# A change to a kernel

A Trainium2 kernel in raw Bass. Each change is traced through the code before it is run; then its result is given, and at the end why.

## The inputs

From the reference program:

~~~python
D_MODEL = 1024
BATCH = 1
SEQ = 256
DEPTH = 1
MEM_LEN = 256
MLA_NOPE = 128
MLA_ROPE = 64
MLA_V = 128
MLA_HEADS = D_MODEL // MLA_V
MLA_KV_RANK = 256
GLA_HEADS = 4
GLA_DK = D_MODEL // 2 // GLA_HEADS
GLA_DV = D_MODEL // GLA_HEADS
GLA_GATE_RANK = 16
GLA_GATE_NORMALIZER = 16.0
GLA_CHUNK = 64
MEM_HEADS = 4
MEM_DQK = 64
MEM_DV = D_MODEL // MEM_HEADS
N_BRANCHES = 3
D_FF = 4 * D_MODEL
ATTN_BLOCK = 128
ROPE_THETA = 10000.0
EPS = 1e-6
IN_SPLITS = (
    MLA_HEADS * (MLA_NOPE + MLA_ROPE),
    MLA_KV_RANK,
    MLA_ROPE,
    GLA_HEADS * GLA_DK,
    GLA_HEADS * GLA_DK,
    GLA_HEADS * GLA_DV,
    GLA_GATE_RANK,
    GLA_HEADS * GLA_DV,
    MEM_HEADS * MEM_DQK,
    N_BRANCHES * D_MODEL,
)
D_IN = sum(IN_SPLITS)
SSM_WIDTH = D_MODEL
SSM_GROUP = 16
SSM_GROUPS = SSM_WIDTH // SSM_GROUP
SSM_STATE = 64
SSM_CHUNK = 128
DT_MIN = 1e-3
DT_MAX = 1e-1
HEAD_DIM = 64
HEADS_PER_GROUP = D_MODEL // 128
DILATED_GROUPS = ((128, 1), (512, 4), (2048, 16))
def setup_inputs(seed=0):
    out = dict(first_inputs(seed))
    for name, value in second_inputs(seed + 1).items():
        if name != "x":
            out[name + "_2"] = value
    return out
def setup_inputs(seed=0):
    import zlib
    import numpy as np
    out = dict(_drawn_inputs(seed))
    spreads = {}
    factors = {'g_mix': 4.056,
     'b_gate': 8.0,
     'g_ckv': 8.0,
     'g_q_nope': 8.0,
     'g_k_nope': 8.0,
     'g_q_rope': 8.0,
     'g_k_rope': 8.0,
     'b_gla_gate': 8.0,
     'g_gla_out': 8.0,
     'g_mem': 8.0,
     'g_q_mem': 8.0,
     'g_k_mem': 8.0,
     'g_ffn': 3.342,
     'norm_w_2': 8.0,
     'lam_re_2': 64.0,
     'lam_im_2': 64.0,
     'log_dt_2': 64.0,
     'b_re_2': 64.0,
     'b_im_2': 64.0,
     'c_re_2': 64.0,
     'c_im_2': 64.0,
     'q_norm_w_2': 8.0,
     'k_norm_w_2': 8.0}
    for name, (base, spread) in spreads.items():
        noise = np.random.default_rng([zlib.crc32(name.encode()), seed]).standard_normal(out[name].shape)
        drawn = base * np.exp(spread * noise) if base else spread * noise
        out[name] = __import__('jax').numpy.asarray(drawn.astype(out[name].dtype))
    for name, factor in factors.items():
        out[name] = (out[name] * factor).astype(out[name].dtype)
    return out
~~~

## The kernel

This version passes the check below. Parts that the changes do not touch are left out, as marked.

~~~python
from contextlib import ExitStack
import concourse.bass as bass
from concourse import mybir
import numpy as np
F32 = mybir.dt.float32
I32 = mybir.dt.int32
ACT = mybir.ActivationFunctionType
ALU = mybir.AluOpType
AX = mybir.AxisListType
P = 128
SEQ = 256
TT = SEQ // P
DM = 1024
KD = DM // P
EPS = 1e-6
MH, NOPE, ROPE, DV = 8, 128, 64, 128
QW = NOPE + ROPE
RANK = 256
GH, GK, GV, GR = 4, 128, 256, 16
EH, EQ, EV = 4, 64, 256
FF = 4 * DM
C_Q = 0
C_CKV = MH * QW
C_GQ = C_CKV + RANK + ROPE
C_GK = C_GQ + GH * GK
C_GV = C_GK + GH * GK
C_GA = C_GV + GH * GV
C_GR = C_GA + GR
# ... lines 29 to 44 left out
RING = 3
# ... lines 46 to 53 left out
for _name, _n in (("g_mix", 8), ("g_mem", 8), ("g_ffn", 8), ("norm_w_2", 8), ("g_ckv", 2), ("g_q_nope", 1),
                  ("g_k_nope", 1), ("b_gla_gate", 4), ("d_skip_2", 8)):
    COLS[_name] = (sum(n for _, n in COLS.values()), _n)
NCOLS = sum(n for _, n in COLS.values())
GAINS = (("g_q_rope", 64), ("g_k_rope", 64), ("g_q_mem", 64), ("g_k_mem", 64), ("g_gla_out", 256),
         ("q_norm_w_2", 192), ("k_norm_w_2", 192))
LEVELS = (64, 32, 16, 8, 4, 2, 1)
T_LANE = 44
# ... lines 62 to 78 stand in the diff
    j += [(f"dv{g}", "w_in_2", C_DVV + DW * g, DW) for g in range(NDIL)]
    j += [(f"zs{i}", "w_in_2", C_ZS + 512 * i, 512) for i in range(2)]
    j += [("za", "w_in_2", C_ZA, DW)]
    j += [(f"dq{g}", "w_in_2", C_DQ + DW * g, DW) for g in range(NDIL)]
# ... lines 83 to 87 left out
    j += [(f"so{i}", "w_ssm_out_2", 512 * i, 512) for i in range(2)]
    j += [(f"wp{i}", "w_o_2", 512 * i, 512) for i in range(2)]
    out += [(n, n, w, 0, DW if w == "w_attn_out_2" else DM, c, m) for n, w, c, m in j]
    return out
# ... lines 92 to 97 stand in the diff
             ("wp0", "wp1"))
# ... lines 99 to 104 stand in the diff
        HALVES += [(_job[0], 0), (_job[0], 1)]
    elif _job[0] == _pair[0]:
# ... lines 107 to 113 stand in the diff
    "x_in0": "first tile of x", "x_in1": "second tile of x", "mem_in": "the memory", "ident_in": "the identity",
    "rows_in": "parameters that become columns", "consts_in": "gains, positions and the gate's weight", "masks_in": "masks and levels",
    "bgate0": "bias of the even gates", "bgate1": "bias of the odd gates", "ssm_in": "state space parameters",
    "weights0": "weights in slot 0", "weights1": "weights in slot 1", "weights2": "weights in slot 2",
    "stored": "tiles of the result in DRAM",
    "half_done": "TensorE: halves of jobs", "taken_act": "ScalarE: outputs out of PSUM", "taken_dve": "outputs out of PSUM",
# ... lines 120 to 125 stand in the diff
    "k_rows": "keys without rotation", "m_rows": "memory attention's queries, then keys",
    "dqk_rows": "one group's queries or keys of the dilated attention",
    "angle": "reduced rotary angles", "rope_ready": "ScalarE: cosines and sines",
    "mla_scores": "heads", "mla_exp": "heads", "mem_scores": "heads", "mem_exp": "heads", "dil_scores": "heads",
    "dil_exp": "heads", "dil_norm": "heads whose probabilities are divided by their sum",
    "gate_ln": "ScalarE: ln(1 + exp(-|x|)) of the forget gates", "silu_sig": "ScalarE: sigmoids of a tile's output gates",
    "silu_done": "a tile's output gates times their sigmoids", "level_diff": "exponents of a level",
    "level_exp": "ScalarE: decays of a level", "level_ready": "decayed queries and keys of a level",
    "amat": "lanes of the products within a tile",
# ... lines 135 to 143 left out
    "u_ready": "state space inputs, even and odd steps stacked", "u2_ready": "halves of those stacks",
    "h_ready": "halves of two tiles of states", "ssm_ready": "TensorE: tiles of state space outputs",
    "ssm_taken": "those tiles out of PSUM", "z_silu": "gates times their sigmoids",
    "gelu_z": "argument of the gelu's sigmoid", "gelu_sig": "ScalarE: that sigmoid", "gelu_ready": "halves of the gelu",
    "yss": "halves of the gated state space output",
    "m_sum": "a tile's half of the gated sum", "result": "a tile's half of the result",
}
def done(name, half):
    return HALVES.index((name, half)) + 1
# ... lines 153 to 158 stand in the diff
    return ("taken_dve" if by_dve else "taken_act",
            sum(o not in own and (o in BY_DVE) == by_dve for o in OUTS[:OUTS.index(name) + 1]))
def build(nc, d, out):
    with ExitStack() as ctx:
        def sb(name, shape, dt=F32):
            return ctx.enter_context(nc.sbuf_tensor(name, shape, dt))
        sems = {name: ctx.enter_context(nc.semaphore(name)) for name in SEMAPHORES}
        def sem(name):
            return sems[name]
# ... lines 168 to 172 left out
        ring = sb("ring", [P, RING, KD * 512])
        hT = sb("hT", [P, KD, SEQ])
# ... lines 175 to 181 left out
        AR = 33700
        arena = sb("arena", [P, AR])
        gain, at = {}, 0
# ... lines 185 to 198 left out
        a1 = Place()
        mem_tok = a1(2048); o_mla = mem_tok
        memT = a1(2048)
        q_tok = a1(3072)
        vg, mq_tok, mk_tok = q_tok[:, 0:2048], q_tok[:, 2048:2560], q_tok[:, 2560:3072]
# ... lines 204 to 206 left out
        qpT = a1(1024)
        kmT, qmT = qpT[:, 0:512], qpT[:, 512:1024]
        knT = a1(2048); o_mem = knT
        kpeT = a1(256)
        kpe = a1(256)
        ckv = a1(640)
        ckvT = a1(512)
        qgT, kgT, bT, dec = a1(1024), a1(1024), a1(1024), a1(1024)
# ... lines 215 to 220 stand in the diff
        aT = a1(256)
        wgate = a1(512)
        junk = a1(1024)
# ... lines 224 to 229 stand in the diff
        cc = a2(4096); srow, cnat = cc[:, 0:1536], cc[:, 1536:3584]
        m0 = a2(256)
        lane = a2(12 * ST)
        ff_at = a2.at
# ... lines 234 to 244 left out
        za = a3(1024)
# ... lines 246 to 264 left out
        pair = [ctx.enter_context(nc.psum_tensor(f"pair{i}", [P, 1024], F32)) for i in range(2)]
        bank = {k: [ctx.enter_context(nc.psum_tensor(f"{k}{i}", [P, 512], F32)) for i in range(2)]
                for k in ("turned", "score")}
        m0_bank = bank["score"][0]
        first, second = (pair[(OUTS.index("up6") + i) % 2] for i in range(2))
        product = {1: bank["turned"][0][:, :], 2: first[:, 0:512], 3: first[:, 512:1024], 4: bank["score"][1][:, :], 5: second[:, 0:512],
                   6: second[:, 512:1024], 7: bank["score"][0][:, :]}
        def quarters(g):
            r = hup[:, 1024 * g:1024 * g + 1024].rearrange("p (k t) -> p k t", t=SEQ)
            slot = STREAMED.index(JOB[f"down{g}"]) % RING
            w = ring[:, slot, :].rearrange("p (k n) -> p k n", n=DM)
            rows = [r[:, 0:2, 0:P], r[:, 2:4, 0:P], r[:, 0:2, P:SEQ], r[:, 2:4, P:SEQ]]
            weights = [w[:, 0:2, 0:512], w[:, 0:2, 512:DM], w[:, 2:4, 0:512], w[:, 2:4, 512:DM]]
# ... lines 278 to 283 stand in the diff
            def rows_of(names):
                for name in names:
                    a, n = COLS[name]
                    sp.dma_start(prow[a:a + n, :], d[name].rearrange("o (a b) -> (o a) b", b=P)).then_inc(sem("rows_in"), 16)
            sp.dma_start(xres[:, 0, :], d["x"][0, 0:P, :]).then_inc(sem("x_in0"), 16)
            sp.dma_start(xres[:, 1, :], d["x"][0, P:2 * P, :]).then_inc(sem("x_in1"), 16)
            rows_of(list(COLS)[4:])
            for n, j in enumerate(STREAMED):
                name, _, w, r0, rows, c0, cols = JOBS[j]
                slot = n % RING
                if n == 2:
# ... lines 295 to 301 stand in the diff
            for t in range(TT):
                for i in range(2):
                    sp.wait_ge(sem("result"), 2 * t + i + 1)
                    sp.dma_start(out[0, P * t:P * t + P, 512 * i:512 * i + 512],
                                 xres[:, t, 512 * i:512 * i + 512]).then_inc(sem("stored"), 16)
            sp.wait_ge(sem("stored"), 64)
        @block.gpsimd
        def _(pool):
            count = [0]
            def link(ins):
                count[0] += 1
                ins.then_inc(sem("pool_step"), 1)
                pool.wait_ge(sem("pool_step"), count[0])
# ... lines 315 to 320 left out
            pool.dma_start(wgate[0:GR, :], d["w_gla_gate"][0]).then_inc(sem("consts_in"), 16)
            for name, w in GAINS:
                src = d[name].rearrange("o a b -> o (a b)") if len(d[name].shape) == 3 else d[name]
                pool.dma_start(gain[name], src.to_broadcast([P, w])).then_inc(sem("consts_in"), 16)
            pool.dma_start(masks[:, :, :], d["c_masks"]).then_inc(sem("masks_in"), 16)
            pool.dma_start(levels.rearrange("p (l n) -> p l n", n=32), d["c_levels"]).then_inc(sem("masks_in"), 16)
            for n, i in enumerate(GATES):
                if n >= 2:
                    pool.wait_ge(sem("taken_dve"), taken(f"gate{GATES[n - 2]}")[1])
                pool.dma_start(bgate[:, 512 * (n % 2):512 * (n % 2) + 512],
                               d["b_gate"][:, 512 * i:512 * i + 512].to_broadcast([P, 512])).then_inc(sem(f"bgate{n % 2}"), 16)
            pool.wait_ge(sem("residual"), taken("wo1")[1])
# ... lines 333 to 351 left out
        def _(act):
            n_turn, count, squared = [0], [0], {}
            def link(ins):
                count[0] += 1
                ins.then_inc(sem("act_step"), 1)
                act.wait_ge(sem("act_step"), count[0])
            def arrived(name, half=1):
                act.wait_ge(sem("half_done"), done(LAST_JOB[name], half))
                return pair[OUTS.index(name) % 2]
            def take(name, dst, func=ACT.Copy, scale=1.0, cols=512):
                for t in range(TT):
                    p = arrived(name, 1 if name in SPLIT_TOKENS else t)
                    ins = act.activation(dst(t), p[:, 512 * t:512 * t + cols], func, scale=scale)
                ins.then_inc(sem("taken_act"), 1)
            def turned(dst, n, scale=None, rows=P):
# ... lines 367 to 369 left out
                src = bank["turned"][i % 2][0:rows, 0:n]
                if scale is None:
                    act.activation(dst, src, ACT.Copy).then_inc(sem("turned_taken"), 1)
                else:
# ... lines 374 to 376 left out
                    ins.then_inc(sem("turned_taken"), 1)
# ... lines 378 to 381 left out
            def row_norm(t, src, lo, name, sink):
                act.activation(sink, src, ACT.Square, accum_out=st[:, 280 + lo // 2 + t:281 + lo // 2 + t]).then_inc(sem(name + "_ss"), 1)
                squared[name] = squared.get(name, 0) + 1
                act.wait_ge(sem(name + "_ss"), squared[name])
            def turned_rows(t, dst, gain_name=None):
                for g in range(2):
                    i = n_turn[0]
                    n_turn[0] += 1
                    act.wait_ge(sem("turned_ready"), i + 1)
                    src = bank["turned"][i % 2][:, :].rearrange("p (k n) -> p k n", n=P)
                    if gain_name is None:
                        ins = act.activation(dst[:, 4 * g:4 * g + 4, P * t:P * t + P], src, ACT.Copy)
                    else:
                        for k in range(4):
                            ins = act.activation(dst[:, 4 * g + k, P * t:P * t + P], src[:, k, :], ACT.Copy,
# ... lines 397 to 402 stand in the diff
                act.wait_ge(sem(f"x_in{t}"), 16)
                row_norm(t, xres[:, t, :], 0, "x", junk)
            turned(pcol[:, :], NCOLS)
            act.wait_ge(sem("turned_taken"), 1)
            for t in range(TT):
                turned_rows(t, hT, "g_mix")
            act.wait_ge(sem("mem_in"), 16)
            for t in range(TT):
# ... lines 411 to 445 stand in the diff
                for k, (a, w, t) in enumerate(parts):
                    s = (soft if tag != "dil" else dsoft)
                    half = (512 if tag != "dil" else 1152) * (n % 2)
                    ins = act.activation(s[:, half + a:half + a + w], s[:, half + a:half + a + w], ACT.Exp,
# ... lines 450 to 461 stand in the diff
                if h == 7:
                    take("mq", lambda t: mq3[:, t, :], cols=256)
                if h == 9:
                    take("mk", lambda t: mk3[:, t, :], cols=256)
                if 1 <= h <= MH:
                    turned(softT[:, 512 * ((h - 1) % 2):512 * ((h - 1) % 2) + 384], 384)
                if h < MH:
                    exps("mla", h, ((0, 128, 0), (128, 256, 1)))
            for t in range(TT):
                if t:
                    act.wait_ge(sem("silu_done"), t)
                act.activation(junk, rg3[:, t, :], ACT.Sigmoid).then_inc(sem("silu_sig"), 1)
# ... lines 474 to 477 left out
            def gate_sigmoid(n, half=None):
# ... lines 479 to 482 left out
                else:
                    act.wait_ge(sem("taken_dve"), taken(f"gate{GATES[n]}")[1])
                act.activation(g, g, ACT.Sigmoid).then_inc(sem("gate_sig"), 1)
            def level_exp(lv):
                act.wait_ge(sem("level_diff"), lv + 1)
                act.activation(dec, dec, ACT.Exp, scale=1.0 / 16.0).then_inc(sem("level_exp"), 1)
# ... lines 489 to 508 left out
            R = srow[0:ST, :].rearrange("p (k n) -> p k n", n=128)
# ... lines 510 to 556 left out
            for n in range(6):
# ... lines 558 to 570 left out
                if n == 2:
                    for i in range(2):
                        act.wait_ge(sem("gelu_z"), i + 1)
                        act.activation(gz[:, 1024 * i:1024 * i + 1024], gz[:, 1024 * i:1024 * i + 1024], ACT.Sigmoid,
                                       scale=1.5957691216057308).then_inc(sem("gelu_sig"), 1)
# ... lines 576 to 592 left out
        def _(dve):
            count, n_score, own = [0], [0], {}
            def link(ins):
                count[0] += 1
                ins.then_inc(sem("dve_step"), 1)
                dve.wait_ge(sem("dve_step"), count[0])
# ... lines 599 to 601 left out
            def mark(ins, name):
                own[name] = own.get(name, 0) + 1
                ins.then_inc(sem(name), 1)
                dve.wait_ge(sem(name), own[name])
            def arrived(name, half=1):
                dve.wait_ge(sem("half_done"), done(LAST_JOB[name], half))
# ... lines 608 to 613 left out
            def tt(o, a, b, op):
                return dve.tensor_tensor(o, a, b, op)
# ... lines 616 to 626 left out
            def row_norm(t, src, dst, lo, name):
                own[name + "_s"] = own.get(name + "_s", 0) + 1
                dve.wait_ge(sem(name + "_ss"), own[name + "_s"])
# ... lines 630 to 632 left out
                mark(dve.tensor_scalar(dst, src, st[:, a + 1:a + 2], None, ALU.mult), name + "_rows")
            def reduce_angle(x, k, rows):
                link(dve.tensor_scalar(k, x, 1.0 / (2 * np.pi), ROUND, ALU.mult, ALU.add))
                link(dve.tensor_scalar(k, k, -ROUND, None, ALU.add))
                for part in (TWO_PI_A, TWO_PI_B, TWO_PI_C):
                    link(dve.scalar_tensor_tensor(x, k, -part, x, ALU.mult, ALU.add))
                link(dve.tensor_scalar(x, x, PI_IN, -PI_IN, ALU.min, ALU.max))
# ... lines 640 to 650 stand in the diff
            for t in range(TT):
# ... lines 652 to 657 stand in the diff
                link(tt(qdec[:, 0:320], ck[:, t, :], ck[:, t, :], ALU.mult))
                link(dve.tensor_reduce(st[:, 284 + t:285 + t], qdec[:, 0:RANK], AX.X, ALU.add))
                link(dve.tensor_reduce(st[:, 286 + t:287 + t], qdec[:, RANK:RANK + ROPE], AX.X, ALU.add))
            mean(st[:, 8:10], st[:, 284:286], RANK)
            mean(st[:, 10:12], st[:, 286:288], ROPE)
            inverse_root(8, 4)
            for t in range(TT):
                mark(dve.tensor_scalar(ck[:, t, 0:RANK], ck[:, t, 0:RANK], st[:, 12 + t:13 + t], None, ALU.mult), "ckv_rows")
# ... lines 666 to 669 left out
            kp = kpe.rearrange("p (t c) -> p t c", c=2 * ROPE)
# ... lines 671 to 674 left out
            step(tt(tmp[1], x2, sin_a, ALU.mult))
            step(tt(tmp[2], x1, sin_a, ALU.mult))
            link(tt(tmp[3], x2, cos_a, ALU.mult))
# ... lines 678 to 683 stand in the diff
                ins = tt(b4[:, 2 * i:2 * i + 2, :], p[:, 512 * i:512 * i + 512].rearrange("p (h s) -> p h s", s=SEQ),
                         bc(col("b_gla_gate", 2 * i, 2).unsqueeze(2), [P, 2, SEQ]), ALU.add)
            mark(ins, "taken_dve")
            dve.wait_ge(sem("gate_ln"), 1)
            link(dve.scalar_tensor_tensor(dec, bT, 0.0, dec, ALU.min, ALU.subtract))
# ... lines 689 to 691 left out
            dve.wait_ge(sem("taken_act"), taken("q2")[1])
            for t in range(TT):
                qt = q_tok[:, MH * QW * t:MH * QW * (t + 1)]
                link(tt(knT[:, 0:1536], qt, qt, ALU.mult))
                s3 = knT[:, 0:1536].rearrange("p (h c) -> p h c", c=QW)
# ... lines 697 to 707 left out
            cosb = bc(cos_a.unsqueeze(2), [P, TT, MH, 32])
            sinb = bc(sin_a.unsqueeze(2), [P, TT, MH, 32])
# ... lines 710 to 712 left out
            step(tt(tmp[1], x2, sinb, ALU.mult))
            step(tt(tmp[2], x1, sinb, ALU.mult))
            link(tt(tmp[3], x2, cosb, ALU.mult))
# ... lines 716 to 721 stand in the diff
            link(tt(knT.rearrange("p (g c) -> p g c", c=NOPE), kn, kn, ALU.mult))
            link(dve.tensor_reduce(st[:, 80:96], knT.rearrange("p (g c) -> p g c", c=NOPE), AX.X, ALU.add))
# ... lines 724 to 729 stand in the diff
                return ins
            def minus(n, name):
                c = 340 + 2 * (n % 4)
# ... lines 733 to 735 left out
            def attend(name, n, dst):
# ... lines 737 to 759 left out
            dve.wait_ge(sem("taken_act"), taken("mk")[1])
# ... lines 761 to 810 left out
            for i in range(9):
# ... lines 812 to 826 left out
                elif i == 2:
                    src = p[:, 0:256].rearrange("p (b n) -> p b n", n=32)
                    link(dve.tensor_copy(am3[0:32, :, 32:64], src[0:32]))
                    taken_score(dve.tensor_copy(am3[64:96, :, 96:128], src[64:96]))
                else:
                    k = i - 3 if i else 5
                    mask = bc(lv3[:, k:k + 1, :], [P, 8, 32])
                    src = p[:, 0:256].rearrange("p (b n) -> p b n", n=32)
# ... lines 835 to 891 left out
            R = srow[0:ST, :].rearrange("p (k n) -> p k n", n=128)
            lr, li, mag, cosr, sinr, kk, fre, fim, den, t1, t2 = (R[:, i, :] for i in (0, 1, 3, 4, 5, 6, 7, 8, 9, 10, 11))
# ... lines 894 to 916 left out
            dve.wait_ge(sem("turned_taken"), T_LANE)
# ... lines 918 to 956 left out
            dve.wait_ge(sem("turned_taken"), T_C)
# ... lines 958 to 976 left out
            def ff(i):
                dve.wait_ge(sem("taken_act"), taken(f"up{i}")[1])
                u = hup[:, 1024 * i:1024 * i + 1024]
                mark(tt(u, u, u, ALU.mult), "ff_ready")
            def mix(g):
                (a11, a12, a21, a22), (b11, b12, b21, b22), (s1, s2, s3, s4), (t2, t3, t4) = quarters(g)
                if g >= 2:
                    dve.wait_ge(sem("half_done"), done(f"down{g - 2}", 1))
# ... lines 985 to 989 left out
                dve.wait_ge(sem(f"weights{n % RING}"), 16 * (n // RING + 1))
# ... lines 991 to 998 left out
            dve.wait_ge(sem("turned_taken"), T_B)
# ... lines 1000 to 1023 left out
            dve.wait_ge(sem("half_done"), done("down7", 1))
            mark(tt(x[1][0], product[4], x[1][0], ALU.add), "residual")
            row_norm(1, xres[:, 1, :], xn3[:, DM:2 * DM], 0, "x")
            def z_silu(z):
                dve.wait_ge(sem("taken_act"), taken(z)[1])
                x = za if z == "za" else zs[:, 1024 * int(z[2]):1024 * int(z[2]) + 1024]
                mark(tt(x, x, raw, ALU.mult), "z_silu")
            def dqk(n):
                g = n % 3
                name, gn = (f"dq{g}", "q_norm_w_2") if n < 3 else (f"dk{g}", "k_norm_w_2")
                dve.wait_ge(sem("taken_act"), taken(name)[1])
# ... lines 1035 to 1052 left out
            for i in range(2):
                dve.wait_ge(sem("taken_act"), taken(f"us{i}")[1])
# ... lines 1055 to 1135 left out
            dve.wait_ge(sem("taken_act"), taken("glu0")[1])
            mark(tt(yssT[:, 0:1024], sig_glu[:, 0:1024], gz[:, 0:1024], ALU.mult), "yss")
            dve.wait_ge(sem("taken_act"), taken("glu1")[1])
# ... lines 1139 to 1141 left out
            s3 = asig.rearrange("p (t c) -> p t c", c=DM)
# ... lines 1143 to 1161 left out
        def _(pe):
# ... lines 1163 to 1170 left out
            def turn(name, blocks):
                b = unit("turned")
                a = 0
                for x in blocks:
                    rows = x.shape[0]
# ... lines 1176 to 1179 left out
            def is_turned(name):
                pe.wait_ge(sem("turned_taken"), turned_at[name])
            def matmuls(name, half):
                j = JOB[name]
                _, o, w, r0, rows, c0, cols = JOBS[j]
# ... lines 1185 to 1212 left out
            finished = [0]
            def half_job(name, half, sub=0, of=1):
                j = JOB[name]
                o = JOBS[j][1]
                if half == 0 and sub == 0:
                    if JOBS[j][2]:
                        n = STREAMED.index(j)
                        pe.wait_ge(sem(f"weights{n % RING}"), 16 * (n // RING + 1))
                    i = OUTS.index(o)
                    if i >= 2 and FIRST_JOB[o] == name:
                        by, v = taken(OUTS[i - 2])
                        pe.wait_ge(sem(by), v)
                mm = matmuls(name, half)
                n = len(mm)
                lo, hi = n * sub // of, n * (sub + 1) // of
                for o_, s, m, a, b in mm[lo:hi]:
                    ins = pe.matmul(o_, s, m, start=a, stop=b)
                if sub == of - 1:
                    assert HALVES[finished[0]] == (name, half), (HALVES[finished[0]], name, half)
                    finished[0] += 1
                    ins.then_inc(sem("half_done"), 1)
            def part(name, q):
                half_job(name, q // 2, q % 2, 2)
            def job(name):
                half_job(name, 0)
                half_job(name, 1)
            def fill(names, i, n):
                for q in range(n * i, n * i + n):
                    if q < 4 * len(names):
                        part(names[q // 4], q % 4)
            def turn_rows(name, x, t):
                for g in range(2):
                    turn(name, [x[:, DM * t + P * k:DM * t + P * k + P] for k in range(4 * g, 4 * g + 4)])
# ... lines 1246 to 1251 stand in the diff
            pe.wait_ge(sem("x_rows"), 1)
            turn_rows("x first", xn1, 0)
            pe.wait_ge(sem("x_rows"), 2)
            turn_rows("x", xn1, 1)
            is_turned("x first")
# ... lines 1257 to 1281 stand in the diff
            q16 = q_tok.rearrange("p (t h c) -> p t h c", t=TT, c=QW)
            k16 = kv_tok.rearrange("p (t h c) -> p t h c", t=TT, c=NOPE + DV)
            def turn_heads(name, x, g):
                turn(name, [x[:, t, h, 0:NOPE] for h in (2 * g, 2 * g + 1) for t in range(TT)])
# ... lines 1286 to 1308 stand in the diff
                    b = unit("score")
                    r = slice(64 * (h % 2), 64 * (h % 2) + 64)
                    for t in range(TT):
                        w = P * (t + 1)
                        o = b[:, P * t:P * t + w]
                        pe.matmul(o, qnT[:, SEQ * h + P * t:SEQ * h + P * t + P], knT[:, SEQ * h:SEQ * h + w], start=True, stop=False)
                        ins = pe.matmul(o, qpT[r, SEQ * (h // 2) + P * t:SEQ * (h // 2) + P * t + P], kpeT[r, 0:w], start=False, stop=True)
# ... lines 1316 to 1338 left out
            vg3 = vg.rearrange("p (t c) -> p t c", c=DM)
            for i in range(9):
# ... lines 1341 to 1352 left out
                if 2 <= i < EH + 2:
                    h = i - 2
                    is_turned(f"mem{h}")
                    pe.wait_ge(sem("taken_act"), taken("mv1")[1])
# ... lines 1357 to 1370 left out
                else:
                    w, blocks = {1: (64, ((0, 0, 64),)), 2: (32, ((0, 0, 32), (64, 64, 96)))}.get(
# ... lines 1373 to 1416 left out
            R = srow[0:ST, :].rearrange("p (k n) -> p k n", n=128)
# ... lines 1418 to 1441 left out
            def multiply(q, g):
                (a11, a12, _, a22), (b11, b12, b21, b22), (s1, s2, s3, s4), (t2, t3, t4) = quarters(g)
                rows, weights = {1: (a11, b11), 2: (a12, b21), 3: (s4, b22), 4: (a22, t4), 5: (s1, b12), 6: (s2, t2), 7: (s3, t3)}[q]
# ... lines 1445 to 1448 left out
            def multiplied(ins, g):
                assert HALVES[finished[0]] == (f"down{g}", 1)
                finished[0] += 1
                ins.then_inc(sem("half_done"), 1)
            pe.wait_ge(sem("turned_taken"), n_unit["turned"])
            pe.wait_ge(sem("m0_taken"), 1)
            for g in range(6):
                n = STREAMED.index(JOB[f"down{g}"])
                pe.wait_ge(sem("ff_ready"), g + 1)
                pe.wait_ge(sem(f"weights{n % RING}"), 16 * (n // RING + 1))
                multiply(1, g)
                if g == 0:
                    by, v = taken("up7")
                    pe.wait_ge(sem(by), v)
# ... lines 1463 to 1472 left out
            pe.wait_ge(sem(f"weights{n % RING}"), 16 * (n // RING + 1))
# ... lines 1474 to 1482 left out
            pe.wait_ge(sem(f"weights{n % RING}"), 16 * (n // RING + 1))
# ... lines 1484 to 1533 left out
            pe.wait_ge(sem("turned_taken"), n_unit["turned"])
# ... lines 1535 to 1668 left out
~~~

## The check

Each version is built for the chip and then run in the instruction-level simulator with its race detector on. The run must end, and the outputs must be finite and agree with the reference within bounds. A version can fail by a data race, a semaphore race, a deadlock, NaN or inf, wrong values, a read of memory that it has not written, or a refusal by the build. The simulator fills memory that was never written with NaN and refuses most reads of bytes that still belong to an earlier tile. The race detector takes semaphore waits and drains, with what follows from them, as order. Queue order serves between TensorE's matmuls and transposes, except in the row-tile case below; on another engine it does not order a compute instruction's write after an earlier compute instruction's read, whatever the distance. It also counts as data races, when nothing orders them, two engines on one PSUM bank and 32-partition quadrant, reads included; two matmuls from different row tiles of one tiling mode into one bank and quadrant; and two Pool instructions in which different Q7 cores both read or both write the same 16 partitions, the cores being counted from each operand's start partition. A wait on an engine's compute instruction covers its earlier compute instructions. Most reads of SBUF or PSUM bytes last written under another tensor's name are refused, padding included.

## Change 1, to the kernel above

~~~diff
--- before.py
+++ after.py
@@ -62,17 +62,19 @@
 T_C = T_LANE + 4
 T_B = T_C + 8
 def jobs_table():
-    j = [("ckv", "w_in", C_CKV, RANK + ROPE), ("gq", "w_in", C_GQ, 512), ("gk", "w_in", C_GK, 512),
-         ("ga", "w_in", C_GA, GR), ("q0", "w_in", C_Q, 512), ("gg", None, 0, 0)]
-    j += [(f"q{i}", "w_in", C_Q + 512 * i, 512) for i in (1, 2)]
-    j += [(f"kv{i}", "w_ukv", 512 * i, 512) for i in range(4)]
-    j += [(f"gv{i}", "w_in", C_GV + 512 * i, 512) for i in range(2)]
-    j += [(f"gr{i}", "w_in", C_GR + 512 * i, 512) for i in range(2)]
+    def halves(g, c0):
+        return [(f"g{g}{'xy'[i]}", f"g{g}{'ab'[i]}", "w_in", 512 * i, 512, c0, DM) for i in range(2)]
+    out = [("ckv", "ckv", "w_in", 0, DM, C_CKV, RANK + ROPE)] + halves(0, C_GQ)
+    out += [("ga", "ga", "w_in", 0, DM, C_GA, GR)] + halves(1, C_Q)
+    out += [("gg", "gg", None, 0, DM, 0, 0), ("q2", "q2", "w_in", 0, DM, C_Q + 1024, 512)]
+    out += [(f"kv{i}", f"kv{i}", "w_ukv", 0, RANK, 512 * i, 512) for i in range(4)]
+    out += halves(2, C_GV)
+    j = [(f"gr{i}", "w_in", C_GR + 512 * i, 512) for i in range(2)]
     j += [("mq", "w_in", C_MQ, 256), ("mk", "w_mem_kv", 0, 256)]
     j += [(f"mv{i}", "w_mem_kv", 256 + 512 * i, 512) for i in range(2)]
     j += [(f"gate{i}", "w_in", C_GATE + 512 * i, 512) for i in (0, 1, 4, 5, 2, 3)]
     j += [(f"wo{i}", "w_o", 512 * i, 512) for i in range(2)]
-    out = [(n, n, w, 0, RANK if w == "w_ukv" else DM, c, m) for n, w, c, m in j]
+    out += [(n, n, w, 0, DM, c, m) for n, w, c, m in j]
     out += [(f"up{i}", f"up{i}", "w_up", 0, DM, 512 * i, 512) for i in range(8)]
     out += [(f"down{g}", "down", "w_down", 512 * g, 512, 0, DM) for g in range(8)]
     j = [(f"us{i}", "w_in_2", C_US + 512 * i, 512) for i in range(2)]
@@ -92,6 +94,7 @@
 JOBS = jobs_table()
 JOB = {job[0]: n for n, job in enumerate(JOBS)}
 OUTS = list(dict.fromkeys(job[1] for job in JOBS if job[1] != "down"))
+GROUPS = [f"g{i}" for i in range(3)]
 LAST_JOB = {job[1]: job[0] for job in JOBS}
 FIRST_JOB = {job[1]: job[0] for job in reversed(JOBS)}
 BY_TOKENS = (("gate2", "gate3"), ("wo0", "wo1"), ("up0", "up1"), ("us0", "us1"), ("so0", "so1"),
@@ -99,6 +102,8 @@
 HALVES = []
 for _job in JOBS:
     _pair = next((x for x in BY_TOKENS if _job[0] in x), None)
+    if _job[1][:-1] in GROUPS:
+        continue
     if _job[1] == "down":
         HALVES.append((_job[0], 1))
     elif _pair is None:
@@ -107,7 +112,7 @@
         HALVES += [(_n, _t) for _t in range(2) for _n in _pair]
 BY_DVE = {"gg", "wo0", "wo1", "so0", "so1", "ao0", "ao1", "wp0", "wp1"} | {f"gate{i}" for i in range(6)}
 SPLIT_TOKENS = ("up0", "up1", "us0", "us1")
-CHANNEL_MAJOR = {"gq", "gk", "ga", "us0", "us1", "zs0", "zs1", "za", "glu0", "glu1"} | {f"up{i}" for i in range(8)}
+CHANNEL_MAJOR = {"ga", "us0", "us1", "zs0", "zs1", "za", "glu0", "glu1"} | {f"up{i}" for i in range(8)}
 STREAMED = [n for n, job in enumerate(JOBS) if job[2]]
 GATES = (0, 1, 4, 5, 2, 3)
 SEMAPHORES = {
@@ -120,6 +125,9 @@
     "turned_ready": "TensorE: groups of transposes", "turned_taken": "ScalarE: groups of transposes out of PSUM",
     "score_ready": "TensorE: banks of scores, values or states", "score_taken": "those banks out of PSUM",
     "act_step": "ScalarE's own", "dve_step": "VectorE's own", "pool_step": "GpSimd's own",
+    "group_product": "TensorE: products of the groups of seven, in order", "group_act": "ScalarE: Q1 and Q5 copied, first block out",
+    "group_rows": "sums of a group's rows", "group_sums": "sums of a group's weights: T1, T3, T2, T4",
+    "group_z": "Q5 less Q7 out of PSUM", "first_out": "Q6 and the second block out of PSUM", "last_out": "the third block out of PSUM",
     "one_ready": "the column of ones", "x_ss": "squares of a tile of x", "mem_ss": "squares of a tile of the memory",
     "x_rows": "normalised tiles of x", "mem_rows": "normalised tiles of the memory", "ckv_rows": "tiles of the latent",
     "kpe_rows": "rotated key, twice", "q_rows": "queries without rotation", "qpe_rows": "rotated queries",
@@ -153,6 +161,8 @@
 def taken(name):
     own = {"wo0": ("residual", 3), "wo1": ("residual", 4),
            "gate2": ("gate_in", 3), "gate3": ("gate_in", 4)}
+    for i, g in enumerate(GROUPS):
+        own[g + "a"], own[g + "b"] = ("first_out", i + 1), ("last_out", i + 1)
     if name in own:
         return own[name]
     by_dve = name in BY_DVE
@@ -215,6 +225,7 @@
         qdec, kdec = a1(1024), a1(1024)
         amat = a1(1024); qpe = amat
         across = a1(512)
+        r_at = a1.at
         r_gla = a1(2048); xn1 = r_gla
         soft = a1(1024)
         softT = a1(1024)
@@ -224,6 +235,9 @@
         levels = a1(192)
         adiag = a1(256)
         bgate = a1(1024)
+        copied_q1, copied_q5, sum_z, sum_v = a1(512), junk[:, 0:512], across, junk[:, 512:1024]
+        sum_t2, sum_t3 = r_gla, arena[:, r_at + 2048:r_at + 4096]
+        sum_rows = [knT, mem_tok, mem_tok]
         a2 = Place()
         cs = a2(ST * 2 * CH)
         bt = a2(4096); tmp_cs = bt
@@ -278,6 +292,15 @@
             s = [x.rearrange("p (k t) -> p k t", t=P) for x in rmix[g % 2]]
             t = [x.rearrange("p (k n) -> p k n", n=512) for x in wmix[g % 2]]
             return rows, weights, s, t
+        def group(i):
+            a, b = (pair[OUTS.index(f"g{i}{x}") % 2] for x in "ab")
+            h = {1: a[:, 0:512], 3: a[:, 512:1024], 2: b[:, 0:512], 4: b[:, 512:1024]}
+            w = [ring[:, STREAMED.index(JOB[f"g{i}{x}"]) % RING, :].rearrange("p (k n) -> p k n", n=DM) for x in "xy"]
+            b11, b12, b21, b22 = (x[:, :, 512 * n:512 * n + 512] for x in w for n in range(2))
+            t2, t3 = (x.rearrange("p (k n) -> p k n", n=512) for x in (sum_t2, sum_t3))
+            s1, s3, s2, s4 = (sum_rows[i][:, 512 * n:512 * n + 512].rearrange("p (k t) -> p k t", t=P) for n in range(4))
+            a11, a12, a21, a22 = (hT[:, k:k + 4, P * t:P * t + P] for t in range(2) for k in (0, 4))
+            return h, (a11, a12, a21, a22), (b11, b12, b21, b22), (s1, s2, s3, s4), (t2, t3)
         block = ctx.enter_context(nc.Block())
         @block.sync
         def _(sp):
@@ -295,7 +318,11 @@
                     sp.dma_start(mem_tok.rearrange("p (t c) -> p t c", c=DM),
                                  d["mem"][0].rearrange("(t p) c -> p t c", p=P)).then_inc(sem("mem_in"), 16)
                 if n >= RING:
-                    sp.wait_ge(sem("half_done"), done(JOBS[STREAMED[n - RING]][0], 1))
+                    before = JOBS[STREAMED[n - RING]][0]
+                    if before[:-1] in GROUPS:
+                        sp.wait_ge(sem("group_product"), 7 * GROUPS.index(before[:-1]) + (4 if before[-1] == "x" else 7))
+                    else:
+                        sp.wait_ge(sem("half_done"), done(before, 1))
                 dst = ring[:, slot, 0:rows // P * cols].rearrange("p (k n) -> p k n", n=cols)
                 src = d[w][0, r0:r0 + rows, c0:c0 + cols].rearrange("(k p) n -> p k n", p=P)
                 sp.dma_start(dst, src).then_inc(sem(f"weights{slot}"), 16)
@@ -397,6 +424,17 @@
                                                  scale=col(gain_name, 4 * g + k))
                     ins.then_inc(sem("turned_taken"), 1)
             memT3 = memT.rearrange("p (k n) -> p k n", n=SEQ)
+            def group_copy(i, q):
+                act.wait_ge(sem("group_product"), 7 * i + (1, 2)[q == 5])
+                if i:
+                    act.wait_ge(sem("first_out"), i)
+                act.activation((copied_q1, copied_q5)[q == 5], group(i)[0][1 if q == 1 else 3], ACT.Copy).then_inc(sem("group_act"), 1)
+            def group_first(i, dst, scale=1.0):
+                act.wait_ge(sem("group_product"), 7 * i + 3)
+                src = group(i)[0][1]
+                if len(dst.shape) == 3:
+                    src = src.rearrange("p (c t) -> p c t", t=P)
+                act.activation(dst, src, ACT.Copy, scale=scale).then_inc(sem("group_act"), 1)
             act.wait_ge(sem("one_ready"), 1)
             act.activation(st[:, 398:399], st[:, 399:400], ACT.Square)
             for t in range(TT):
@@ -411,35 +449,43 @@
                 row_norm(t, mem_tok[:, DM * t:DM * t + DM], 4, "mem", junk)
             ck = ckv.rearrange("p (t c) -> p t c", c=RANK + ROPE)
             take("ckv", lambda t: ck[:, t, :], cols=RANK + ROPE)
-            for t in range(TT):
-                turned_rows(t, memT3, "g_mem")
+            group_copy(0, 1)
+            turned_rows(0, memT3, "g_mem")
+            group_copy(0, 5)
+            qg3, kg3 = (x.rearrange("p (c s) -> p c s", s=SEQ) for x in (qgT, kgT))
+            group_first(0, qg3[:, :, 0:P], GK ** -0.5)
+            turned_rows(1, memT3, "g_mem")
             act.wait_ge(sem("angle"), 1)
             link(act.activation(rope[:, 1, :, :], rope[:, 1, :, :], ACT.Sin))
             act.activation(rope[:, 0, :, :], rope[:, 0, :, :], ACT.Sin).then_inc(sem("rope_ready"), 1)
-            take("gq", lambda t: qgT[:, 512 * t:512 * t + 512], scale=GK ** -0.5)
-            take("gk", lambda t: kgT[:, 512 * t:512 * t + 512])
+            act.wait_ge(sem("last_out"), 1)
+            act.activation(qg3[:, :, P:SEQ], qg3[:, :, P:SEQ], ACT.Copy, scale=GK ** -0.5)
             p = arrived("ga")
             act.activation(aT[0:GR, :], p[0:GR, 0:SEQ], ACT.Copy).then_inc(sem("taken_act"), 1)
             q3 = q_tok.rearrange("p (t c) -> p t c", c=MH * QW)
-            take("q0", lambda t: q3[:, t, 0:512])
+            group_copy(1, 1)
             turned(ckvT, 512, [col("g_ckv", 0), col("g_ckv", 1)])
             turned(kpeT, 256)
+            group_copy(1, 5)
+            group_first(1, q3[:, 0, 0:512])
             act.wait_ge(sem("taken_dve"), taken("gg")[1])
             link(act.activation(dec, bT, ACT.Abs))
             link(act.activation(dec, dec, ACT.Exp, scale=-1.0))
             act.activation(dec, dec, ACT.Ln, bias=1.0).then_inc(sem("gate_ln"), 1)
-            for i in (1, 2):
-                take(f"q{i}", lambda t: q3[:, t, 512 * i:512 * i + 512])
+            take("q2", lambda t: q3[:, t, 1024:1536])
             k3 = kv_tok.rearrange("p (t c) -> p t c", c=MH * (NOPE + DV))
             for i in range(4):
                 take(f"kv{i}", lambda t: k3[:, t, 512 * i:512 * i + 512])
             for g in range(4):
                 turned(qnT[:, 512 * g:512 * g + 512], 512, [col("g_q_nope")])
+            vg3 = vg.rearrange("p (t c) -> p t c", c=DM)
+            group_copy(2, 1)
             for g in range(2):
                 turned(qpT[:, 512 * g:512 * g + 512], 512)
+            group_copy(2, 5)
+            group_first(2, vg3[:, 0, 0:512])
             for g in range(4):
                 turned(knT[:, 512 * g:512 * g + 512], 512, [col("g_k_nope")])
-            vg3 = vg.rearrange("p (t c) -> p t c", c=DM)
             rg3 = r_gla.rearrange("p (t c) -> p t c", c=DM)
             def exps(tag, n, parts):
                 act.wait_ge(sem(tag + "_scores"), n + 1)
@@ -450,12 +496,9 @@
                                          bias=st[:, 340 + 2 * (n % 4) + t:341 + 2 * (n % 4) + t],
                                          accum_out=st[:, 350 + 2 * (n % 4) + t:351 + 2 * (n % 4) + t])
                 ins.then_inc(sem(tag + "_exp"), 1)
-            take("gv0", lambda t: vg3[:, t, 0:512])
             mq3 = mq_tok.rearrange("p (t c) -> p t c", c=EH * EQ)
             mk3 = mk_tok.rearrange("p (t c) -> p t c", c=EH * EQ)
             for h in range(MH + 2):
-                if h == 1:
-                    take("gv1", lambda t: vg3[:, t, 512:1024])
                 if h in (3, 5):
                     i = (h - 3) // 2
                     take(f"gr{i}", lambda t: rg3[:, t, 512 * i:512 * i + 512])
@@ -640,11 +683,61 @@
                 link(dve.tensor_scalar(k, x, -1.0, None, ALU.mult))
                 link(tt(k, k, x, ALU.min))
                 return dve.tensor_scalar(k, k, np.pi / 2, None, ALU.add)
+            def group_rows(i):
+                _, (a11, a12, a21, a22), _, (s1, s2, s3, s4), _ = group(i)
+                mark(tt(s1, a21, a22, ALU.subtract), "group_rows")
+                mark(tt(s3, a11, a21, ALU.subtract), "group_rows")
+                link(tt(s2, s3, a22, ALU.add))
+                mark(tt(s4, a12, s2, ALU.subtract), "group_rows")
+            def weights_in(name):
+                n = STREAMED.index(JOB[name])
+                dve.wait_ge(sem(f"weights{n % RING}"), 16 * (n // RING + 1))
+            def group_t1(i):
+                _, _, (b11, b12, _, _), _, (t2, _) = group(i)
+                weights_in(f"g{i}x")
+                if i:
+                    dve.wait_ge(sem("group_product"), 7 * i - 1)
+                mark(tt(t2, b11, b12, ALU.add), "group_sums")
+            def group_t3(i):
+                _, _, (_, b12, _, b22), _, (_, t3) = group(i)
+                weights_in(f"g{i}y")
+                if i:
+                    dve.wait_ge(sem("group_product"), 7 * i - 3)
+                mark(tt(t3, b12, b22, ALU.add), "group_sums")
+            def group_t2(i):
+                _, _, (_, _, _, b22), _, (t2, _) = group(i)
+                dve.wait_ge(sem("group_product"), 7 * i + 2)
+                mark(tt(t2, t2, b22, ALU.add), "group_sums")
+            def group_z(i):
+                dve.wait_ge(sem("group_product"), 7 * i + 4)
+                dve.wait_ge(sem("group_act"), 3 * i + 2)
+                mark(tt(sum_z, copied_q5, group(i)[0][4], ALU.subtract), "group_z")
+            def group_t4(i):
+                _, _, (_, _, b21, b22), _, (t2, _) = group(i)
+                dve.wait_ge(sem("group_product"), 7 * i + 5)
+                mark(tt(b22, t2, b21, ALU.add), "group_sums")
+            def blocks(x, dst):
+                return x.rearrange("p (c t) -> p c t", t=P) if len(dst.shape) == 3 else x
+            def group_middle(i, c12, c22):
+                h = group(i)[0]
+                dve.wait_ge(sem("group_product"), 7 * i + 6)
+                dve.wait_ge(sem("group_act"), 3 * i + 3)
+                link(tt(sum_v, h[2], copied_q1, ALU.subtract))
+                mark(tt(c12, blocks(h[3], c12), blocks(sum_v, c12), ALU.add), "first_out")
+                link(tt(c22, blocks(sum_z, c22), blocks(sum_v, c22), ALU.add))
+            def group_last(i, c21):
+                dve.wait_ge(sem("group_product"), 7 * i + 7)
+                mark(tt(c21, blocks(group(i)[0][4], c21), blocks(sum_v, c21), ALU.subtract), "last_out")
             mark(dve.memset(st[:, 399:400], 1.0), "one_ready")
             for t in range(TT):
                 row_norm(t, xres[:, t, :], xn1[:, DM * t:DM * t + DM], 0, "x")
+            dve.wait_ge(sem("turned_taken"), 5)
+            group_rows(0)
+            group_t1(0)
             for t in range(TT):
                 row_norm(t, mem_tok[:, DM * t:DM * t + DM], mem_tok[:, DM * t:DM * t + DM], 4, "mem")
+            group_t3(0)
+            group_t2(0)
             dve.wait_ge(sem("consts_in"), 16 * (6 + len(GAINS)))
             link(dve.tensor_copy(posf[:, :], posi[:, :]))
             ang, turns = rope[:, 1, :, :], rope[:, 0, :, :]
@@ -652,6 +745,14 @@
                 link(dve.tensor_scalar(ang[:, t, 0:32], inv[:, 0:32], posf[:, t:t + 1], None, ALU.mult))
                 link(dve.tensor_scalar(ang[:, t, 32:40], inv[:, 32:40], posf[:, TT + t:TT + t + 1], None, ALU.mult))
             mark(reduce_angle(ang, turns, P), "angle")
+            group_z(0)
+            dve.wait_ge(sem("turned_taken"), 9)
+            group_rows(1)
+            group_t4(0)
+            qg3, kg3 = (x.rearrange("p (c s) -> p c s", s=SEQ) for x in (qgT, kgT))
+            group_middle(0, kg3[:, :, 0:P], kg3[:, :, P:SEQ])
+            group_t1(1)
+            group_last(0, qg3[:, :, P:SEQ])
             dve.wait_ge(sem("taken_act"), taken("ckv")[1])
             ck = ckv.rearrange("p (t c) -> p t c", c=RANK + ROPE)
             for t in range(TT):
@@ -678,6 +779,13 @@
             for i in range(2):
                 link(tt(kp[:, :, 64 * i:64 * i + 32], tmp[0], tmp[1], ALU.subtract))
                 mark(tt(kp[:, :, 64 * i + 32:64 * i + 64], tmp[2], tmp[3], ALU.add), "kpe_rows")
+            qt3 = q_tok.rearrange("p (t c) -> p t c", c=MH * QW)
+            group_t3(1)
+            group_t2(1)
+            group_z(1)
+            group_t4(1)
+            group_middle(1, qt3[:, 0, 512:1024], qt3[:, 1, 512:1024])
+            group_last(1, qt3[:, 1, 0:512])
             p = arrived("gg")
             b4 = bT.rearrange("p (h s) -> p h s", s=SEQ)
             for i in range(2):
@@ -716,6 +824,7 @@
             qp4 = qpe.rearrange("p (t h c) -> p t h c", t=TT, c=ROPE)
             link(tt(qp4[:, :, :, 0:32], tmp[0], tmp[1], ALU.subtract))
             mark(tt(qp4[:, :, :, 32:64], tmp[2], tmp[3], ALU.add), "qpe_rows")
+            group_t1(2)
             dve.wait_ge(sem("taken_act"), taken("kv3")[1])
             k16 = kv_tok.rearrange("p (g c) -> p g c", c=NOPE + DV)
             kn = k16[:, :, 0:NOPE]
@@ -724,6 +833,13 @@
             mean(st[:, 80:96], st[:, 80:96], NOPE)
             inverse_root(80, 16)
             mark(tt(kn, kn, bc(st[:, 96:112].unsqueeze(2), [P, 16, NOPE]), ALU.mult), "k_rows")
+            vg3 = vg.rearrange("p (t c) -> p t c", c=DM)
+            group_t3(2)
+            group_t2(2)
+            group_z(2)
+            group_t4(2)
+            group_middle(2, vg3[:, 0, 512:1024], vg3[:, 1, 512:1024])
+            group_last(2, vg3[:, 1, 0:512])
             def scores(buf, n, parts, scale, name):
                 for src, dst, mask, a in parts:
                     ins = dve.tensor_tensor_reduce(dst, src, mask, scale, -3e38, ALU.add, ALU.max, st[:, a:a + 1])
@@ -1246,6 +1362,59 @@
             def ktiles(x, w=DM):
                 v = x.rearrange("p (t c) -> p t c", c=w)
                 return [v[:, t, P * k:P * k + P] for k in range(w // P) for t in range(TT)]
+            def group_multiply(i, q, channels=False):
+                h, (a11, a12, a21, a22), (b11, b12, b21, b22), (s1, s2, s3, s4), (t2, t3) = group(i)
+                a, b = OUTS.index(f"g{i}a"), OUTS.index(f"g{i}b")
+                def came(name):
+                    n = STREAMED.index(JOB[name])
+                    pe.wait_ge(sem(f"weights{n % RING}"), 16 * (n // RING + 1))
+                def summed(n):
+                    pe.wait_ge(sem("group_sums"), 4 * i + n)
+                def rows_summed(n):
+                    pe.wait_ge(sem("group_rows"), 3 * min(i, 1) + n)
+                def free(out):
+                    by, v = taken(out)
+                    pe.wait_ge(sem(by), v)
+                if q == 1:
+                    came(f"g{i}x")
+                    if a >= 2:
+                        free(OUTS[a - 2])
+                    bank_, rows, weights = 1, a11, b11
+                elif q == 5:
+                    summed(1)
+                    rows_summed(1)
+                    bank_, rows, weights = 3, s1, t2
+                elif q == 2:
+                    came(f"g{i}y")
+                    pe.wait_ge(sem("group_act"), 3 * i + 1)
+                    bank_, rows, weights = 1, a12, b21
+                elif q == 7:
+                    summed(2)
+                    rows_summed(2)
+                    free(OUTS[b - 2])
+                    bank_, rows, weights = 4, s3, t3
+                elif q == 3:
+                    rows_summed(3)
+                    pe.wait_ge(sem("group_act"), 3 * i + 2)
+                    bank_, rows, weights = 3, s4, b22
+                elif q == 6:
+                    summed(3)
+                    bank_, rows, weights = 2, s2, t2
+                else:
+                    summed(4)
+                    pe.wait_ge(sem("group_z"), i + 1)
+                    bank_, rows, weights = 4, a22, b22
+                onto = q in (2, 3, 4)
+                if channels:
+                    for c in range(4):
+                        for k in range(4):
+                            ins = pe.matmul(h[bank_][:, P * c:P * c + P], weights[:, k, P * c:P * c + P], rows[:, k, :],
+                                            start=not onto and c == 0 and k == 0, stop=k == 3, skip_group_check=True)
+                else:
+                    for k in range(4):
+                        ins = pe.matmul(h[bank_], rows[:, k, :], weights[:, k, :], start=not onto and k == 0, stop=k == 3,
+                                        skip_group_check=True)
+                ins.then_inc(sem("group_product"), 1)
             pe.wait_ge(sem("ident_in"), 16)
             pe.wait_ge(sem("rows_in"), 16 * len(COLS))
             turn("cols", [prow[:, :]])
@@ -1257,25 +1426,29 @@
             half_job("ckv", 0)
             is_turned("x")
             half_job("ckv", 1)
-            half_job("gq", 0)
+            group_multiply(0, 1, True)
+            group_multiply(0, 5, True)
             pe.wait_ge(sem("mem_rows"), 1)
             turn_rows("mem", mem_tok, 0)
-            half_job("gq", 1)
+            group_multiply(0, 2, True)
             pe.wait_ge(sem("mem_rows"), 2)
             turn_rows("mem", mem_tok, 1)
-            job("gk")
+            for q in (7, 3, 6, 4):
+                group_multiply(0, q, True)
             job("ga")
-            job("q0")
+            group_multiply(1, 1)
+            group_multiply(1, 5)
             pe.wait_ge(sem("ckv_rows"), 2)
             ck = ckv.rearrange("p (t c) -> p t c", c=RANK + ROPE)
             turn("ckv", [ck[:, t, P * k:P * k + P] for k in range(2) for t in range(TT)])
             pe.wait_ge(sem("kpe_rows"), 2)
             turn("kpe", [kpe[:, P * t:P * t + P] for t in range(TT)])
+            for q in (2, 7, 3, 6, 4):
+                group_multiply(1, q)
             pe.wait_ge(sem("taken_act"), taken("ga")[1])
             pe.wait_ge(sem("consts_in"), 16 * (6 + len(GAINS)))
             job("gg")
-            for i in (1, 2):
-                job(f"q{i}")
+            job("q2")
             is_turned("ckv")
             for i in range(4):
                 job(f"kv{i}")
@@ -1286,23 +1459,21 @@
             pe.wait_ge(sem("q_rows"), 1)
             for g in range(4):
                 turn_heads("qn", q16, g)
-            half_job("gv0", 0)
+            group_multiply(2, 1)
             pe.wait_ge(sem("qpe_rows"), 1)
             for g in range(2):
                 turn("qp", ktiles(qpe, MH * ROPE)[4 * g:4 * g + 4])
-            half_job("gv0", 1)
-            half_job("gv1", 0)
+            group_multiply(2, 5)
+            group_multiply(2, 2)
             pe.wait_ge(sem("k_rows"), 1)
-            turn_heads("kn", k16, 0)
-            turn_heads("kn", k16, 1)
-            half_job("gv1", 1, 0, 4)
-            turn_heads("kn", k16, 2)
-            turn_heads("kn", k16, 3)
-            half_job("gv1", 1, 1, 4)
+            for g in range(4):
+                turn_heads("kn", k16, g)
+            for q in (7, 3, 6):
+                group_multiply(2, q)
             is_turned("kn")
             for h in range(MH + 2):
                 if h == 0:
-                    part("gv1", 3)
+                    group_multiply(2, 4)
                 else:
                     fill(["gr0", "gr1", "mq", "mk", "mv0"], h - 1, 2)
                 if h < MH:
~~~

### Trace

1. The hunks in order, with what each touches.
 - Job table: gq, gk, q0, q1, gv0 and gv1 become g0, g1 and g2, each with two K-half weight jobs (x, y) and two outputs (a, b).
 - `HALVES` skips the groups; `CHANNEL_MAJOR` loses gq and gk.
 - Seven semaphores are added. `taken` maps g*a and g*b to `first_out` and `last_out`.
 - Arena: `copied_q1` takes 512 new columns. The other scratch aliases junk, across, r_gla, soft/softT, knT and mem_tok.
 - `group(i)`: PSUM halves, ring views and operand blocks.
 - SP: ring reuse waits on `group_product`.
 - ScalarE: copies Q1 and Q5 and takes the first block. VectorE: sums and the other three blocks. TensorE: `group_multiply` in the order 1,5,2,7,3,6,4.

2. Algebra. s1=a21-a22, s3=a11-a21, s2=a11-a21+a22, s4=a12-s2; t1=b11+b12, t2=t1+b22, t3=b12+b22, t4=t2+b21. Winograd's scheme with a12, a22, b12 and b21 negated gives c11=Q1+Q2, c12=(Q6-Q1)+Q5+Q3, c22=(Q6-Q1)+Q5-Q7, c21=Q7+Q4-(Q6-Q1). The code has `sum_v`=Q6-Q1, `sum_z`=Q5-Q7, bank 3 = Q5+Q3 and bank 4 = Q7+Q4, with c21 = bank 4 - v. All four signs agree.

3. Block indices. The `hT` generator yields t=0,k=0; t=0,k=4; t=1,k=0; t=1,k=4: a11, a12, a21, a22. The ring views yield b11 and b12 from x, b21 and b22 from y; 4·1024 columns fill one slot exactly. Group 0 spans gq and gk, so c11/c21 go to qgT and c12/c22 to kgT. Channel layout: `weights[:, k, P*c...]` as stationary gives [channel, token], matching `"p (c s) -> p c s"`.

4. Does `start=not onto and c == 0 and k == 0` lose sums? The Trainium skill's PSUM page says a first matmul clears the written bits of the whole bank, and later ones overwrite where the bit is clear. Blocks c=1..3 therefore overwrite at k=0 and add afterwards. Q2, Q3 and Q4 find their bits set and add. Sound.

5. PSUM pairs. Output indices: ckv 0, g0a 1, g0b 2, ga 3, g1a 4, g1b 5, gg 6, q2 7, kv0-3 8-11, g2a 12, g2b 13, gr0 14. Bank 1: Q2 waits `group_act` 3i+1, after the copy of Q1. Bank 3: Q3 waits 3i+2. Bank 4: Q4 waits `group_z`. Bank 2 is covered by the wait before Q7 on `OUTS[b - 2]`. ga waits `first_out` 1, which follows `group_act` 3 and the read of bank 3; g1a waits `last_out` 1, after both reads of g0b. No two engines meet in one bank. Each VectorE instruction has a single PSUM input.

6. Ring. Streamed: ckv 0, g0x 1, g0y 2, ga 3, g1x 4, g1y 5, q2 6, kv0-3 7-10, g2x 11, g2y 12, gr0 13. g1x waits product 4 (Q7), which waited for T3, the last reader of b12. g1y waits product 7 (Q4), after T4 was written over b22; `group_t4` itself waits product 5 (Q3), the last reader of the original b22. kv0 waits 11, kv1 14, gr1 18, mq 21. VectorE's weight waits are 16 and 32 for slots 1 and 2; group 2 waits 64 on slot 2 and 80 on slot 0. The next load of each slot follows a product that needed VectorE's sums, so a later increment cannot meet an earlier wait.

7. Scratch lifetimes.
 - t2 lies over xn1. `turned_taken` 5 is 1 column group plus 4 groups of x, so xn1 has been read and hT is written.
 - t2 in place waits 7i+2 (Q5). The next T1 waits 7i-1: 6 for i=1, which is Q6. T3 waits 4, which is Q7.
 - `group_rows(1)` writes mem_tok after `turned_taken` 9 = 5 + 4, the transposes of the memory. Group 2 reuses these rows through `3 * min(i, 1)`, since hT is the same.
 - copied_q1 and copied_q5 are rewritten only after `first_out` i, which follows both VectorE reads.
 - junk: ScalarE's squares end with a wait on `mem_ss` before copied_q5. VectorE's sum_v follows `group_act` 3. The sigmoid that writes junk comes after ScalarE takes gr1, whose TensorE job waited for `last_out` 3.

8. Can vg, an alias of q_tok, be overwritten too early? `group_first(2)` waits product 17. TensorE issued it after the "qn" transposes and after `pe.wait_ge(sem("qpe_rows"), 1)`, so VectorE's rotary reads are covered too. VectorE's own vg blocks wait 20 and 21. Closed.

9. Deadlock, group 0. VectorE: rows, T1, mem rows, T3, T2 (product 2), angle, z (product 4, act 2), `turned_taken` 9, T4, middle, T1(1), last. ScalarE: copy Q1, mem turn 0, copy Q5, first (product 3), mem turn 1, then angle. TensorE needs T1 for Q5 before turning mem 0; T1 precedes `mem_rows`. ScalarE reaches turn 1 without needing angle. T1(1) needs g1x, loaded after product 4 and after ckv. No cycle.

10. Group 1. TensorE runs Q1 and Q5, then the ckv and kpe turns, then Q2. VectorE's ckv work follows last(0); its cosines come from ScalarE before that engine waits `last_out` 1. ScalarE copies Q1 before turning ckv and copies Q5 after kpe. T3(1) and onward follow kpe on VectorE. gg comes after Q4, and VectorE reaches it after last(1). Consistent.

11. Group 2. ScalarE: copy Q1, qp turns, copy Q5, first, kn turns. TensorE: Q1, qp, Q5, Q2, kn, Q7, Q3, Q6, then Q4 at h == 0. T1(2) precedes the key work and T3(2) follows `k_rows`. All waits are satisfied in order, and VectorE's mla scores follow last(2).

12. Counts. `taken_act` excludes group outputs, and ScalarE's remaining takes (ckv, ga, q2, kv0...) follow `OUTS`. `HALVES` skips what TensorE no longer reports. Six outputs and six streamed jobs leave, and six of each arrive, so later pair and slot parities hold. The number of transposes is unchanged, so `T_LANE` stands.

13. Space. Printed a1 allocations plus an inferred 6144 columns for kv_tok and qnT reach 33088; 512 more make 33600 of 33700. This rests on lines 204-206, which are left out. So are the places of `tmp` in the rotary steps, which run while T1(1) (r_gla) and group 1's row sums (mem_tok) live. No printed line shows an overlap.

14. In-place scale of c21. ScalarE waits `last_out` 1 before scaling `qg3[:, :, P:SEQ]`, while c11 is scaled in `group_first`. All of q gets GK ** -0.5 once and k gets none, as before.

15. Forecast: no fault is met. The riskiest access is T4 written into ring block b22, closed by the wait on 7i+5 and by the reload's wait on 7i+7. What remains open is hidden scratch placement.

Verdict before the run: it passes the check (chance of passing: 82 in 100).

### Result

The version passed the check. It also gave the right result on a Trainium2 chip.

## Why change 1 passed

A near version deadlocked:

~~~text
DeadlockException: Deadlock detected!
simulate(): machine quiescent with 22 timeline(s) still parked — deadlock:
  Core 0: PE waits for ACT, ACT waits for PE.
  Core 0: PE is stuck at I-3354 (Matmult, kernel.py:1409): group_act (Sem125) is 3 and must be >= 4. ACT I-332 (Activation, kernel.py:425) would add 1, but comes 2 instructions after I-329, where ACT is stuck; 5 more instructions would add to it.
  Core 0: ACT is stuck at I-329 (Activation, kernel.py:458): half_done (Sem114) is 4 and must be >= 6. PE I-3386 (Matmult, kernel.py:1339) would add 1, but comes 25 instructions after I-3354, where PE is stuck; 115 more instructions would add to it.
[cut]
~~~

From that version to this one:

~~~diff
--- before.py
+++ after.py
@@ -103,5 +103,7 @@
 for _job in JOBS:
     _pair = next((x for x in BY_TOKENS if _job[0] in x), None)
-    if _job[1] == "down" or _job[1][:-1] in GROUPS:
+    if _job[1][:-1] in GROUPS:
+        continue
+    if _job[1] == "down":
         HALVES.append((_job[0], 1))
     elif _pair is None:
@@ -317,5 +319,9 @@
                                  d["mem"][0].rearrange("(t p) c -> p t c", p=P)).then_inc(sem("mem_in"), 16)
                 if n >= RING:
-                    sp.wait_ge(sem("half_done"), done(JOBS[STREAMED[n - RING]][0], 1))
+                    before = JOBS[STREAMED[n - RING]][0]
+                    if before[:-1] in GROUPS:
+                        sp.wait_ge(sem("group_product"), 7 * GROUPS.index(before[:-1]) + (4 if before[-1] == "x" else 7))
+                    else:
+                        sp.wait_ge(sem("half_done"), done(before, 1))
                 dst = ring[:, slot, 0:rows // P * cols].rearrange("p (k n) -> p k n", n=cols)
                 src = d[w][0, r0:r0 + rows, c0:c0 + cols].rearrange("(k p) n -> p k n", p=P)
@@ -1410,7 +1416,4 @@
                                         skip_group_check=True)
                 ins.then_inc(sem("group_product"), 1)
-                if q in (7, 4):
-                    assert HALVES[finished[0]] == (f"g{i}{'x' if q == 7 else 'y'}", 1), HALVES[finished[0]]
-                    finished[0] += 1
             pe.wait_ge(sem("ident_in"), 16)
             pe.wait_ge(sem("rows_in"), 16 * len(COLS))
~~~

The risk is bookkeeping: TensorE reports group products on `group_product`, while every other job is counted by its place in `HALVES`, the list `done()` turns into waits on `half_done`. The two must not mix. In this version `if _job[1][:-1] in GROUPS: continue` keeps the groups out of `HALVES`, so `done("ga", 1)` is 4: two halves of ckv, two of ga. Ring reloads behind a group job wait on `group_product` instead, at 7i+4 for x and 7i+7 for y.

The near version put g0x and g0y into `HALVES`, and TensorE advanced only Python's `finished[0]` for them; no instruction incremented `half_done`. `done("ga", 1)` became 6, and the message shows it: ACT needs at least 6 with `half_done` at 4. That ACT instruction is likely `p = arrived("ga")`. Two instructions later comes `group_copy(1, 1)`, whose increment raises `group_act` to 4. TensorE needs that 4, likely at Q2 of group 1 (`3 * i + 1`), and no further half is reported until it moves. Hence the cycle. The assertion passed because Python's count, not the semaphore, was tested. The deciding rule comes from the code: a wait computed as a place in a list, as `done()` computes it from `HALVES`, needs one increment per entry up to that place. A chip result is printed for the final version alone.

The trace in hindsight. The forecast was right. Step 12 decided it: "`HALVES` skips what TensorE no longer reports" is exactly the point on which the near version broke, and step 6 has the ring waits right (11, 14, 18, 21). Step 5 has one false detail: "after both reads of g0b" counts two, but VectorE reads g0b three times (bank 4 in `group_z`, bank 2 for `sum_v`, bank 4 in `group_last`). The wait on `last_out` 1 still covers all three. Step 13 rested on left-out lines: the 6144 columns inferred for kv_tok and qnT, and the place of `tmp`. The pass settles that the build found space and that no overlap was detected in the simulator.

To carry over. When jobs move to a new completion semaphore, check that every wait computed from the old job list drops them, including buffer-reload waits, and that each remaining entry has a real increment behind it rather than only a Python counter.
